# A change to a kernel

A Trainium2 kernel in Tile. Each change is traced through the code before it is run; then its result is given, and at the end why.

## The inputs

From the reference program:

~~~python
D_MODEL = 1024
BATCH = 1
SEQ = 1024
DEPTH = 1
HEAD_DIM = 64
H_NSA = 4
H_DIL = 6
H_SB = 6
DIL_PAIRS = ((128, 1), (512, 4), (2048, 16))
N_DIL_GROUPS = len(DIL_PAIRS)
H_PER_DIL = H_DIL // N_DIL_GROUPS
CMP_LEN = 32
CMP_STRIDE = 16
CMP_HIDDEN = 128
SEL_BLOCK = 64
SEL_TOPK = 16
WIN_NSA = 512
Q_BLOCK = 128
D_FF = 4 * D_MODEL
N_SOFTMAX_HEADS = H_NSA + H_DIL
RMS_EPS = 1e-6
NEG_INF = -1e30
FORCE_BONUS = 1e4
NSA_Q_W = H_NSA * HEAD_DIM
NSA_KV_W = 6 * HEAD_DIM
NSA_GATE_W = 3 * H_NSA
DIL_W = 3 * H_DIL * HEAD_DIM
SB_W = 3 * H_SB * HEAD_DIM
D_PROJ = NSA_Q_W + NSA_KV_W + NSA_GATE_W + DIL_W + SB_W
PROJ_SPLITS = (NSA_Q_W, NSA_Q_W + NSA_KV_W, NSA_Q_W + NSA_KV_W + NSA_GATE_W,
               NSA_Q_W + NSA_KV_W + NSA_GATE_W + DIL_W)
D_CAT = (H_NSA + H_PER_DIL + H_SB) * HEAD_DIM
kernel_name = 'hybrid_nsa_dilated_stickbreak_block'
_drawn_inputs = setup_inputs
def setup_inputs(seed: int = 0) -> dict:
    key = jax.random.key(seed)
    ks = jax.random.split(key, 12)
    f32 = jnp.float32
    def nrm(k, shape, fan_in):
        return jax.random.normal(k, shape, f32) * (fan_in ** -0.5)
    def gain(k, shape):
        return 1.0 + 0.02 * jax.random.normal(k, shape, f32)
    return {
        'x': jax.random.normal(ks[0], (BATCH, SEQ, D_MODEL), f32),
        'norm_mix': gain(ks[1], (DEPTH, D_MODEL)),
        'norm_mlp': gain(ks[2], (DEPTH, D_MODEL)),
        'w_in': nrm(ks[3], (DEPTH, D_MODEL, D_PROJ), D_MODEL),
        'qk_gain_nsa': gain(ks[4], (DEPTH, 4, HEAD_DIM)),
        'qk_gain_dil': gain(ks[5], (DEPTH, 2, HEAD_DIM)),
        'cmp_pe': 0.1 * jax.random.normal(ks[6], (DEPTH, 2, CMP_LEN, HEAD_DIM), f32),
        'cmp_w1': nrm(ks[7], (DEPTH, 2, CMP_LEN * HEAD_DIM, CMP_HIDDEN), CMP_LEN * HEAD_DIM),
        'cmp_w2': nrm(ks[8], (DEPTH, 2, CMP_HIDDEN, HEAD_DIM), CMP_HIDDEN),
        'w_out': nrm(ks[9], (DEPTH, D_CAT, D_MODEL), D_CAT),
        'w_up': nrm(ks[10], (DEPTH, D_MODEL, D_FF), D_MODEL),
        'w_down': nrm(ks[11], (DEPTH, D_FF, D_MODEL), D_FF),
    }
def setup_inputs(seed=0):
    import zlib
    import numpy as np
    out = dict(_drawn_inputs(seed))
    spreads = {}
    factors = {'norm_mix': 4.368,
     'norm_mlp': 3.256,
     'qk_gain_nsa': 8.0,
     'qk_gain_dil': 8.0,
     'cmp_pe': 3.781}
    for name, (base, spread) in spreads.items():
        noise = np.random.default_rng([zlib.crc32(name.encode()), seed]).standard_normal(out[name].shape)
        drawn = base * np.exp(spread * noise) if base else spread * noise
        out[name] = jnp.asarray(drawn.astype(out[name].dtype))
    for name, factor in factors.items():
        out[name] = (out[name] * factor).astype(out[name].dtype)
    return out
~~~

## The kernel

This version passes the check below. Parts that the changes do not touch are left out, as marked.

~~~python
from contextlib import ExitStack
import numpy as np
import concourse.bass as bass
import concourse.tile as tile
from concourse import mybir
from concourse._compat import with_exitstack
from concourse.masks import make_identity
F32 = mybir.dt.float32
F32R = mybir.dt.float32r
AF = mybir.ActivationFunctionType
OP = mybir.AluOpType
AX = mybir.AxisListType.X
S, D, HD, DFF = 1024, 1024, 64, 4096
NB = S // 128
EPS = 1e-6
WMAX = 268
SLOPES = [float(v) for v in np.exp2(-8.0 * np.arange(1, 11, dtype=np.float32) / np.float32(10)).astype(np.float32)]
A, B = slice(0, 64), slice(64, 128)
DIL_PAIRS = [((1, 0), (2, 0)), ((0, 0), (0, 1)), ((1, 1), (2, 1))]
def _w_in_groups():
    kv, gate, dil, sb = 256, 640, 652, 1804
    r = lambda c, n=64: list(range(c, c + n))
# ... lines 23 to 25 left out
    for p in range(3):
        for j, name in enumerate(('sbq', 'sbk', 'sbv')):
            groups[name, p] = r(sb + 384 * j + 128 * p, 128)
    for p, pair in enumerate(DIL_PAIRS):
        col = lambda j, u: r(dil + 384 * j + 128 * u[0] + 64 * u[1])
        groups['dqk', p] = [c for j in range(2) for u in pair for c in col(j, u)]
        groups['dv', p] = [c for u in pair for c in col(2, u)]
    return groups
W_GROUPS = _w_in_groups()
W_OFF = {}
_o = 0
for _k, _v in W_GROUPS.items():
    W_OFF[_k] = _o
    _o += 8 * len(_v)
@with_exitstack
def tile_trunk(ctx, tc, x, xT, w_in, w_out, w_up, w_down, cw1, cw2, small, t_nsa, t_dil, out):
    nc = tc.nc
    PS = bass.MemoryType.PSUM
    consts = ctx.enter_context(tc.tile_pool(name="consts", bufs=1))
    stat = ctx.enter_context(tc.tile_pool(name="stat", bufs=6))
    psum = ctx.enter_context(tc.tile_pool(name="psum", bufs=1, space=PS))
    dram = ctx.enter_context(tc.tile_pool(name="dram", bufs=1, space=bass.MemoryType.DRAM))
    def ps_dense():
        return psum.tile([128, 512], F32, tag="dense", bufs=2, name="pd")
    def ps_s():
        return psum.tile([128, 512], F32, tag="s", bufs=3, name="pscore")
    def ps_tp():
        return psum.tile([128, 512], F32, tag="tp", bufs=2, name="ptp")
    def ps_o():
        return psum.tile([128, 512], F32, tag="o", bufs=1, name="po")
    cat_d = dram.tile([768, S], F32, name="cat_d")
    xch = dram.tile([2, 2, 2, 512, 2], F32, name="xch")
    q_d, k_d, v_d = [dram.tile([6, 2, 128, S], F32, name=n) for n in ("q_d", "k_d", "v_d")]
    kl_d = dram.tile([6, 128, S], F32, name="kl_d")
    nq_d = dram.tile([4, 128, 512], F32, name="nq_d")
    q_r, k_r, v_r, kl_r = [t.bitcast(F32R) for t in (q_d, k_d, v_d, kl_d)]
    sm_t = consts.tile([128, 53], F32, name="sm_t")
    gains, g1, g2, peT = sm_t[:, 0:5], sm_t[:, 5:13], sm_t[:, 13:21], sm_t[:, 21:53]
    ident = consts.tile([128, 128], F32, name="ident")
    mhalf = consts.tile([128, 1], F32, name="mhalf")
    qg = consts.tile([128, 13], F32, name="qg")
    gates = consts.tile([128, NB, 12], F32, name="gates")
    rs = consts.tile([128, 6, NB], F32, name="rs")
    r_n, e_n, nr_n, e_p, r2 = rs[:, 0], rs[:, 1], rs[:, 2], rs[:, 3], rs[:, 4]
    kc_d = consts.tile([128, 64], F32R, name="kc_d")
    kc_l = consts.tile([64, 64], F32R, name="kc_l")
    v_c = consts.tile([64, 128], F32R, name="v_c")
    def put_hi(dst, src, g=None):
        if g is None:
            nc.scalar.copy(dst, src)
        else:
            nc.scalar.activation(dst, src, AF.Copy, scale=g)
    def put(dst_hi, dst_lo, src, g=None, pool=False):
        put_hi(dst_hi, src, g)
        if g is None:
            eng = nc.gpsimd if pool else nc.vector
            eng.tensor_tensor(dst_lo, src, dst_hi.bitcast(F32), op=OP.subtract)
        else:
            nc.vector.scalar_tensor_tensor(dst_lo, src, g, dst_hi.bitcast(F32), op0=OP.mult, op1=OP.subtract)
    actx = ExitStack()
    hctx = ExitStack()
    slots = actx.enter_context(tc.tile_pool(name="slots", bufs=11))
    ckp = actx.enter_context(tc.tile_pool(name="ck", bufs=10))
    ptp = actx.enter_context(tc.tile_pool(name="pT", bufs=3))
    tabs = actx.enter_context(tc.tile_pool(name="tabs", bufs=1))
    hpool = hctx.enter_context(tc.tile_pool(name="hT", bufs=1, side="right"))
    wpool = hctx.enter_context(tc.tile_pool(name="wpool", bufs=3, side="right"))
    stg = hctx.enter_context(tc.tile_pool(name="stg", bufs=6, side="right"))
    hT_hi = hpool.tile([128, 8, S], F32R, name="hT_hi")
    hT_lo = hpool.tile([128, 8, S], F32R, name="hT_lo")
    r_bc = hpool.tile([128, S], F32, name="r_bc")
    def slot(name, dt=F32R):
        return slots.tile([128, S], dt, tag="slot", name=name)
    def ck(name, dt=F32):
        return ckp.tile([128, 2 * WMAX], dt, tag="ck", name=name)
    def sg_t(name, dt=F32):
        return stg.tile([128, 2 * WMAX], dt, tag="stg", name=name)
    def load_w(key):
        if key[0] == 'w1':
            n, pieces, src, o0 = 128, 2, cw1[key[1]], 0
        else:
            n = len(W_GROUPS[key])
            pieces, src, o0 = 1 if n == 128 else 2, w_in, W_OFF[key]
        res = []
        for i in range(pieces):
            k = 8 if key[0] == 'w1' else 8 // pieces
            o = o0 + i * k * n
            hi = wpool.tile([128, 4 * WMAX], F32R, tag="whi", name="whi")
            lo = wpool.tile([128, 4 * WMAX], F32R, tag="wlo", name="wlo")
            m = k * n // 2
            for c in (0, m):
                raw = wpool.tile([128, 2 * WMAX], F32, tag="wraw", bufs=WRAW, name="wraw")[:, :m]
                nc.sync.dma_start(raw, src[:, o + c:o + c + m])
                put(hi[:, c:c + m], lo[:, c:c + m], raw, pool=True)
            res.append(tuple(t[:, :k * n].rearrange("p (k c) -> p k c", c=n) for t in (hi, lo)))
        return res
    def w_at(W, d, total=8):
        hi, lo = W[d * len(W) // total]
        return hi[:, d % (total // len(W))], lo[:, d % (total // len(W))]
    def by_residue(t):
        return t.rearrange("p (j u r) -> p j r u", j=2, r=4)
    def tokens(t, d, tb, perm):
        if not perm:
            return t[:, d, 128 * tb:128 * tb + 128]
        return by_residue(t[:, d])[:, tb // 4, tb % 4]
    clock = [0.0]
    pending = []
    WRAW = 2
    FLIP, START, END = 1.6, 5.0, 2.5
    SLOTS = 11
    live = [4]
    blocked = [False]
    class At:
        def __init__(self, t):
            self.t = t
    def take(n):
        while live[0] + n > SLOTS:
            blocked[0] = True
            yield None
        blocked[0] = False
        live[0] += n
    def free(n):
        live[0] -= n
    def later(delay, f):
        pending.append((clock[0] + delay, f))
    def run_due(all_=False):
        while pending and (all_ or pending[0][0] <= clock[0]):
            pending.pop(0)[1]()
    def tick(cost):
        clock[0] += cost
        run_due()
    def proj_tok(W, n, tb, perm):
        ps = ps_dense()
        for d in range(8):
            whi, wlo = w_at(W, d)
            for j, (a, b) in enumerate(((hT_hi, whi), (hT_hi, wlo), (hT_lo, whi))):
                nc.tensor.matmul(ps[:, :n], tokens(a, d, tb, perm), b,
                                 start=(d == 0 and j == 0), stop=(d == 7 and j == 2))
            yield 0.00128 * n
        return ps
    def proj_T_step(ps, W, half, d):
        cs = slice(512 * half, 512 * half + 512)
        whi, wlo = w_at(W, d)
        for j, (a, b) in enumerate(((whi, hT_hi), (wlo, hT_hi), (whi, hT_lo))):
            nc.tensor.matmul(ps, a, b[:, d, cs], start=(d == 0 and j == 0), stop=(d == 7 and j == 2))
    def proj_T(W, half):
        ps = ps_dense()
        for d in range(8):
            proj_T_step(ps, W, half, d)
            yield 0.65
        return ps
    def normed_blocks(W, n, nh, tb0, e_t, perm=False, scaled=0):
        xn, sq = sg_t("xn"), sg_t("sq")
        v = xn[:, :2 * n].rearrange("p (t c) -> p t c", t=2)
        sv = sq[:, :128 * nh].rearrange("p (t c) -> p t c", t=2)
        for i in range(2):
            ps = yield from proj_tok(W, n, tb0 + i, perm)
            nc.scalar.copy(v[:, i, :], ps[:, :n])
            nc.scalar.activation(sv[:, i], ps[:, :64 * nh], AF.Square)
        ss = stat.tile([128, 2, 4], F32, tag="hss", bufs=3, name="hss")
        s = ss[:, :, :nh]
        nc.vector.tensor_reduce(s, sv.rearrange("p t (h d) -> p t h d", d=64), axis=AX, op=OP.add)
        nc.vector.scalar_tensor_tensor(s, s, 1.0 / HD, e_t[:, tb0:tb0 + 2].unsqueeze(2).to_broadcast([128, 2, nh]),
                                       op0=OP.mult, op1=OP.add)
        nc.gpsimd.tensor_tensor(s, s, mhalf.unsqueeze(2).to_broadcast([128, 2, nh]), op=OP.pow)
        if scaled:
            nc.vector.tensor_copy(ss[:, :, nh:nh + scaled],
                                  r_n[:, tb0:tb0 + 2].unsqueeze(2).to_broadcast([128, 2, scaled]))
        m = nh + scaled
        for i in range(2):
            h4 = v[:, i, :64 * m].rearrange("p (h d) -> p h d", d=64)
            nc.vector.tensor_tensor(h4, h4, ss[:, i, :m].unsqueeze(2).to_broadcast([128, m, 64]), op=OP.mult)
        return v
    def pair_T(v2, c0):
        tp = ps_tp()
        for i in range(4):
            nc.tensor.transpose(tp[:, 128 * i:128 * i + 128], v2[i // 2][:, i % 2, c0:c0 + 128], ident)
        return tp
    w_ahead, w_keys = [], [('sbq', 0), ('sbk', 0), ('sbv', 0), ('sbq', 1), ('sbk', 1), 'kvc', ('sbv', 1), ('w1', 0),
                           ('dv', 0), ('w1', 1), ('dqk', 0), ('dqk', 1), ('dv', 1), ('dqk', 2), ('dv', 2),
                           ('sbq', 2), ('sbk', 2), ('sbv', 2), 'kv', 'q']
    def fetch_w():
        w_ahead.append(load_w(w_keys.pop(0)))
    def next_w():
        while w_keys and len(w_ahead) < 2:
            fetch_w()
        return w_ahead.pop(0)
    nc.sync.dma_start(sm_t, small)
    fetch_w()
    make_identity(nc, ident)
    ident_r, ahead = [consts.tile([128, 128], F32R, name=n) for n in ("ident_r", "ahead")]
    nc.scalar.copy(ident_r, ident)
    msk = hpool.tile([128, 128], F32, tag="diag", bufs=2, name="msk")
    nc.gpsimd.memset(msk, 0.0)
    nc.gpsimd.affine_select(out=msk, in_=msk, pattern=[[-1, 128]], base=0, channel_multiplier=1,
                            compare_op=OP.is_gt, fill=-1e30)
    nc.scalar.copy(ahead, msk)
    nc.vector.memset(mhalf, -0.5)
    ones = hpool.tile([128, 128], F32, name="ones")
    nc.vector.memset(ones, 1.0)
    pqk = [ps_dense(), ps_dense()], [ps_s(), ps_s()]
    Wqk = [w_ahead.pop(0)]
    for d in range(8):
        xr = slot("xr", F32)
        nc.sync.dma_start(xr, xT[128 * d:128 * d + 128])
        put(hT_hi[:, d], hT_lo[:, d], xr, g1[:, d:d + 1])
        if d == 0:
            Wqk.append(load_w(w_keys.pop(0)))
        for W, pp in zip(Wqk, pqk):
            for half in range(2):
                proj_T_step(pp[half], W, half, d)
        clock[0] += 2.6
        if d == 5:
            fetch_w()
    raw0 = [slot("raw0", F32) for _ in range(3)]
    ebc = slot("ebc", F32)
    for t, pp in zip(raw0, pqk):
        for half in range(2):
            nc.scalar.copy(t[:, 512 * half:512 * half + 512], pp[half])
    for tb in range(NB):
        xr = slot("xs", F32)
        nc.gpsimd.dma_start(xr, x[128 * tb:128 * tb + 128])
        nc.scalar.activation(ebc, xr, AF.Square, accum_out=r_n[:, tb:tb + 1])
    nc.vector.tensor_scalar(r_n, r_n, 1.0 / D, EPS, op0=OP.mult, op1=OP.add)
    nc.vector.tensor_scalar(e_n, r_n, EPS, None, op0=OP.mult)
    nc.gpsimd.tensor_tensor(r_n, r_n, mhalf.to_broadcast([128, NB]), op=OP.pow)
    nc.vector.tensor_scalar(nr_n, r_n, -1.0, None, op0=OP.mult)
    def spread(col, dst, q):
        tp = ps_tp()
        for i in range(4):
            dg = hpool.tile([128, 128], F32, tag="diag", bufs=2, name="diag")
            nc.vector.tensor_scalar(dg, ident, col[:, 4 * q + i:4 * q + i + 1], None, op0=OP.mult)
            nc.tensor.matmul(tp[:, 128 * i:128 * i + 128], ones, dg, start=True, stop=True)
        nc.scalar.copy(dst[:, 512 * q:512 * q + 512], tp)
    def spread_all():
        for q in range(2):
            spread(r_n, r_bc, q)
            spread(e_n, ebc, q)
    def residue_order():
        tp = ps_tp()
        for b in range(NB):
            nc.tensor.transpose(tp[:, b:b + 1], by_residue(ebc[0:1])[:, b // 4, b % 4], ident[0:1, 0:1])
        nc.vector.tensor_copy(e_p, tp[:, 0:NB])
    for h in range(10):
        src = gains[:, 0:1] if h < 4 else gains[:, 2:3]
        sl = SLOPES[6 + h] if h < 4 else SLOPES[h - 4] * (1 if h < 6 else 4)
        nc.vector.tensor_scalar(qg[:, h:h + 1], src, 0.125 / sl, None, op0=OP.mult)
    for p, pair in enumerate(DIL_PAIRS):
        for r, u in zip((A, B), pair):
            i = 4 + 2 * u[0] + u[1]
            nc.vector.tensor_copy(qg[r, 10 + p:11 + p], qg[r, i:i + 1])
    nsa = {}
    def nsa_kv(W_kv):
# ... lines 279 to 281 left out
        for half in range(2):
            v2 = []
            for tb0 in (4 * half, 4 * half + 2):
                v = yield from normed_blocks(W_kv, 268, 2, tb0, e_n, scaled=2)
                v2.append(v)
                ts = slice(tb0, tb0 + 2)
                for vt, c in ((v_s, 128), (v_w, 192)):
                    w = vt.rearrange("p (t c) -> p t c", t=8)[:, ts]
                    put(w[:, :, 0:64], w[:, :, 64:128], v[:, :, c:c + 64])
                for i in range(2):
                    nc.scalar.activation(gates[:, tb0 + i], v[:, i, 256:268], AF.Exp, scale=nr_n[:, tb0 + i:tb0 + i + 1])
                nc.vector.tensor_scalar(gates[:, ts], gates[:, ts], 1.0, None, op0=OP.add)
                nc.vector.reciprocal(gates[:, ts], gates[:, ts])
            def fin(half=half, v2=v2):
                cs = slice(512 * half, 512 * half + 512)
                tp = pair_T(v2, 0)
                for r, kd, kl in ((A, ks_d, ks_l), (B, kw_d, kw_l)):
                    put(kd[A, cs], kl[A, cs], tp[r], gains[r, 1:2])
                    put_hi(kd[B, cs], tp[r], gains[r, 1:2])
            later(6.0, fin)
    def nsa_q(W_q, half):
        v2 = []
        for i in range(2):
            v2.append((yield from normed_blocks(W_q, 256, 4, 4 * half + 2 * i, e_n)))
        if half == 0:
            yield from take(2)
        def fin(p):
            tp = pair_T(v2, 128 * p)
            if half == 0:
                t = nsa['q', 0, p] = slot("nq").rearrange("p (h t) -> p h t", h=2)
                t = [t[:, 0], t[:, 1]]
            else:
                t = [sg_t("tnq", F32R)[:, :512] for _ in range(2)]
            for i, r in ((0, A), (1, B)):
                put(t[i][A], t[i][B], tp[r], qg[r, 2 * p + i:2 * p + i + 1])
                if half == 1:
                    nc.sync.dma_start(nq_d[2 * p + i], t[i].bitcast(F32))
        for p in range(2):
            later(6.0, lambda p=p: fin(p))
    def compress(c, rawT, W):
        yield from take(3)
        R = slot("R", F32)
# ... lines 324 to 326 left out
        for par, o in ((0, A), (1, B)):
            src = bass.AP(tensor=base.tensor, offset=base.offset + par, ap=[base.ap[0], [2, 16], [16, 63]])
            pe = peT[o, 16 * c:16 * c + 16]
            nc.vector.tensor_tensor(Rv[o, :, 0:63], src, pe.unsqueeze(2).to_broadcast([64, 16, 63]), op=OP.add)
        Rs = [slot("Rs").rearrange("p (s n) -> p s n", s=2) for _ in range(2)]
        for t, src in zip(Rs, (R[:, 0:512], R[:, 512:1024])):
            put(t[:, 0], t[:, 1], src)
        free(1)
        yield 0.04
        return hidden(c, Rs, W)
    def hidden(c, Rs, W):
        for _ in range(12):
# ... lines 339 to 341 left out
        for l in range(16):
            R = Rs[l // 8][:, :, 64 * (l % 8):64 * (l % 8) + 64]
# ... lines 344 to 360 left out
        uh, ul, w2h, w2l = [cy[:, 64 * i:64 * i + 64] for i in range(4)]
        put(uh, ul, u)
        nc.sync.dma_start(w2, cw2[c])
        put(w2h, w2l, w2)
        def fin():
            pk = ps_s()
            nc.tensor.matmul(pk[:64, :64], uh, w2h, start=True, stop=False)
            nc.tensor.matmul(pk[:64, :64], uh, w2l, start=False, stop=False)
            nc.tensor.matmul(pk[:64, :64], ul, w2h, start=False, stop=True)
            if c == 1:
                put(v_c[:, 0:64], v_c[:, 64:128], pk[:64, :64])
            else:
                kx, kj, kss = cx[0:64, 192:256], cx[0:64, 256:320], cx[0:64, 320:321]
# ... lines 374 to 377 left out
                nc.vector.tensor_scalar(kx, kx, kss, None, op0=OP.mult)
                later(3.0, lambda: fin2(kx))
        later(5.0, fin)
    def fin2(kx):
        tp = ps_tp()
        nc.tensor.transpose(tp[:64, :64], kx, ident[:64, :64])
        put(kc_d[A], kc_l, tp[:64, :64], gains[A, 4:5])
        put_hi(kc_d[B], tp[:64, :64], gains[A, 4:5])
        later(4.0, lambda: done.add('cmp'))
    ntab = tabs.tile([128, 1217], F32, name="ntab")
    nc.sync.dma_start(ntab, t_nsa)
    dtab = tabs.tile([128, 512], F32, name="dtab")
    nc.sync.dma_start(dtab, t_dil)
    t_sel, t_edge, t_cmp, vm = ntab[:, 0:S], ntab[:, S:S + 128], ntab[:, S + 128:S + 192], ntab[:, S + 192:S + 193]
    def put_rows(dst, pair, cs, same, swapped):
        for t, first, step in ((same, A, 192 * S), (swapped, B, 64 * S)):
            base = dst[pair, 0, first, cs]
            ap = bass.AP(tensor=base.tensor, offset=base.offset, ap=[[step, 2]] + [list(e) for e in base.ap])
            nc.sync.dma_start(ap, t.bitcast(F32))
    def spill_qk(pair, j, cs, hi, lo):
        if j == 0:
            put_rows(q_d, pair, cs, hi, lo)
        else:
            put_rows(k_d, pair, cs, hi, hi)
            nc.sync.dma_start(kl_d[pair, :, cs], lo.bitcast(F32))
    def end_T(src, pair, j, half):
        cs = slice(512 * half, 512 * half + 512)
        t, hi, lo = sg_t("tq")[:, :512], sg_t("thi", F32R)[:, :512], sg_t("tlo", F32R)[:, :512]
        nc.vector.tensor_tensor(t, src, r_bc[:, cs], op=OP.mult)
        put(hi, lo, t, pool=True)
        spill_qk(pair, j, cs, hi, lo)
    def spill_T(W, pair, j, half):
        ps = yield from proj_T(W, half)
        end_T(ps, pair, j, half)
    def end_v(src, pair, half, perm):
        cs = slice(512 * half, 512 * half + 512)
        t = sg_t("vt")[:, :512]
        if not perm:
            nc.vector.tensor_tensor(t, src, r_bc[:, cs], op=OP.mult)
        else:
            s4, r4 = [a.rearrange("p (u r) -> p r u", r=4) for a in (src, r_bc[:, cs])]
            nc.vector.tensor_tensor(t.rearrange("p (r u) -> p r u", r=4), s4, r4, op=OP.mult)
        def fin():
            tp = ps_tp()
            for i in range(4):
                nc.tensor.transpose(tp[:, 128 * i:128 * i + 128], t[:, 128 * i:128 * i + 128], ident)
            tv = tp.rearrange("p (t c) -> p t c", t=4)
            for h in range(2):
                vs = sg_t("vs", F32R)
                w = vs[:, :512].rearrange("p (t c) -> p t c", t=4)
                put(w[:, :, 0:64], w[:, :, 64:128], tv[:, :, 64 * h:64 * h + 64])
                nc.sync.dma_start(v_d[pair, h, :, cs], vs[:, :512].bitcast(F32))
        later(2.5, fin)
    def spill_v(W, pair, perm, half):
        ps = yield from proj_T(W, half)
        end_v(ps, pair, half, perm)
    def spill_dqk(W, p, half):
# ... lines 435 to 437 left out
        for i in range(2):
            v2.append((yield from normed_blocks(W, 256, 4, 4 * half + 2 * i, e_p if perm else e_n, perm=perm)))
        def fin(j, g):
            tp = pair_T(v2, 128 * j)
            hi, lo = sg_t("thi", F32R)[:, :512], sg_t("tlo", F32R)[:, :512]
            put(hi, lo, tp, g)
            spill_qk(pair, j, slice(512 * half, 512 * half + 512), hi, lo)
        for j, g in ((0, qg[:, 10 + p:11 + p]), (1, gains[:, 3:4])):
            later(6.0, lambda j=j, g=g: fin(j, g))
    def load_heads(pair, half, heads=(0, 1)):
        qs, ks = slice(512 * half, 512 * half + 512), slice(0, 512 * half + 512)
        n = len(heads)
        hs = slice(heads[0], heads[0] + n)
        rows = [(A, B)[h] for h in heads]
        by_head = lambda d, cs: d[pair, hs, :, cs].rearrange("h p s -> p h s")
        halves = lambda t: t.rearrange("p (h s) -> p h s", h=2)
        if half == 0 and n == 2:
            q, k, v = [halves(slot(nm)) for nm in "qkv"]
            kl = ck("kl", F32R)[:, :512]
# ... lines 457 to 476 left out
    def scores(q, r, n, kd, kl, masked=False):
        ps = ps_s()
        w = 128 * kd.shape[1] if len(kd.shape) == 3 else kd.shape[1]
        o = ps[:, :w] if len(kd.shape) == 2 else ps[:, :w].rearrange("p (j c) -> p j c", c=128)
        cs = slice(128 * n, 128 * n + 128)
        nc.tensor.matmul(o, q[:, cs], kd, start=True, stop=False)
        if masked:
            nc.tensor.matmul(o[:, w - 128:w], ident_r, ahead, start=False, stop=False)
        nc.tensor.matmul(o, q[r, cs], kl, start=False, stop=True)
        return ps
    def biased(ps, w, table, slope, p, acc, prev):
        nc.vector.tensor_tensor_reduce(out=p, in0=ps[:, :w], in1=table, scale=-slope,
                                       scalar=3.0e38 if prev is None else prev,
                                       op0=OP.add, op1=OP.min, accum_out=acc)
    def expo(p, nm, acc):
        nc.scalar.activation(p, p, AF.Exp, bias=nm, scale=-1.0, accum_out=acc)
    def times(p, c):
        nc.vector.tensor_scalar(p, p, c, None, op0=OP.mult)
    def pv(segs):
# ... lines 496 to 506 left out
        held = {}
        def flip(grp):
            tp = ps_tp()
            hi = ptp.tile([128, 512], F32R, tag="pThi", name="pThi")
            lo = ptp.tile([128, 512], F32R, tag="pTlo", name="pTlo")
# ... lines 512 to 554 left out
    def fold(po, w=256):
        tmp = stat.tile([64, 512], F32, tag="otmp", bufs=2, name="otmp")[:, :w]
        nc.scalar.copy(tmp, po[B, :w])
        nc.vector.tensor_tensor(tmp, po[A, :w], tmp, op=OP.add)
        return tmp
    class Unit:
# ... lines 561 to 563 left out
        slots = 0
        def load(self):
            pass
        def end(self):
            pass
    class Nsa(Unit):
        def __init__(self, hp, n):
            self.hp, self.n, self.ent = hp, n, [[], []]
            tiles = 2 * (n + 1 + min(n + 1, 5))
            self.cost_a, self.cost_b = 0.107 * (tiles + 2), 0.215 * (tiles + 2)
            self.half, self.need = n // 4, ('cmp', 'q0') if n < 4 else ('q1',)
            self.slots = int(n == 4)
        def load(self):
            if self.slots:
                t = nsa['q', 1, self.hp] = slot("nq").rearrange("p (h t) -> p h t", h=2)
                hs = slice(2 * self.hp, 2 * self.hp + 2)
                nc.gpsimd.dma_start(t, nq_d.bitcast(F32R)[hs].rearrange("h p t -> p h t"))
        def end(self):
            if self.n % 4 == 3:
                free(1)
            if (self.hp, self.n) == (1, NB - 1):
                free(6)
# ... lines 586 to 614 left out
        def probs(self):
# ... lines 616 to 618 left out
            self.st = {h: stat.tile([128, 16], F32, tag="st", name="st") for h in hs}
# ... lines 620 to 627 left out
            for h in hs:
                pcs[h] = ckp.tile([128, 192], F32, tag="sm", bufs=4, name="pc")
# ... lines 630 to 635 left out
        def out(self):
            n, hp = self.n, self.hp
            po = yield from pv([(0, [((a[0], b[0]), a[1], a[2]) for a, b in zip(*self.ent)])])
            tmp = fold(po)
            dst = cat_d[128 * hp:128 * hp + 128, 128 * n:128 * n + 128]
            nc.sync.dma_start(dst.rearrange("(h d) t -> d h t", h=2), tmp.rearrange("p (h t) -> p h t", h=2))
    class Sb(Unit):
        def __init__(self, p, i, m):
            self.p, self.i, self.m = p, i, m
            tiles = 4 * m + 3
            self.cost_a, self.cost_b = 0.107 * tiles, 0.215 * tiles
            self.half, self.need = m // 2, (('sb', p, m // 2),)
            self.slots = 0 if i or m % 2 else 3 * (self.half + 1)
        def load(self):
            if self.slots:
                sb_heads[self.p, self.half] = load_heads(self.p, self.half)
        def end(self):
            if self.i == 1 and self.m % 2 == 1:
                free(3 * (self.half + 1))
# ... lines 655 to 674 left out
        def probs(self):
            self.head = sb_heads[self.p, self.half][self.i]
            self.a, self.after = [{}, {}], {}
            for c0 in (512, 0):
                for n in (2 * self.m, 2 * self.m + 1):
                    if c0 < 128 * (n + 1):
                        self.weights(n, c0)
                        yield 0.00084 * min(512, 128 * (n + 1) - c0)
        def out(self):
            m, v = self.m, self.head[3]
            order = [2 * m, 2 * m + 1] + list(reversed(range(2 * m)))
            po = yield from pv([(0, [((self.a[0].get(j), self.a[1][j]), v[:, 128 * j:128 * j + 128], 128)
                                     for j in order])])
            tmp = fold(po)
            row = 384 + 128 * self.p + 64 * self.i
            nc.sync.dma_start(cat_d[row:row + 64, 256 * m:256 * m + 256], tmp)
    sb_heads = {}
    class Dil(Unit):
        def __init__(self, h, half):
            self.h, self.half = h, half
            self.slots = 5 * (half + 1)
            self.need = (('dil', 0), ('dil', 1)) if h == 0 else (('dil', 1), ('dil', 2))
        def end(self):
            free(self.slots)
        def load(self):
            h, hd = self.h, {}
            hd[1], hd[2] = load_heads(3 + 2 * h, self.half)
            hd[0] = load_heads(4, self.half, (h,))[0]
            self.hd = hd
        def probs(self):
            h, half, hd = self.h, self.half, self.hd
            sl = [SLOPES[2 * g + h] for g in range(3)]
            self.stN, self.stP, self.oN, self.oP = [stat.tile([128, 4, 2], F32, tag="stx", bufs=8, name="stx")
                                                    for _ in range(4)]
            stN, stP = self.stN, self.stP
            acc_t = stat.tile([128, 4], F32, tag="dacc", bufs=2, name="dacc")
# ... lines 711 to 740 left out
            nc.sync.dma_start(dP.rearrange(res, r=4), stP)
            nc.sync.dma_start(self.oN, dP.rearrange(nat, p=128))
            q, k, kl, _, r = hd[0]
            for i in range(4):
                n = 4 * half + i
                if i % 2 == 0:
                    pn.append(ck("pn"))
                c0 = 128 * max(0, n - 1)
                w = 128 * (n + 1) - c0
# ... lines 750 to 753 left out
                yield 0.00042 * w * 2
            nc.sync.dma_start(dN.rearrange(nat, p=128), stN)
            nc.sync.dma_start(self.oP, dN.rearrange(res, r=4))
        def coef(self, st, ot):
            c = stat.tile([128, 3, 4], F32, tag="dcoef", bufs=4, name="dcoef")
# ... lines 759 to 770 left out
        def out(self):
# ... lines 772 to 775 left out
            for ro in range(4):
                times(pp[ro], cP[:, ro:ro + 1])
                keys = ((1, 0), (2, 0)) if half == 0 else ((1, 0), (1, 1), (2, 1), (2, 0))
                segs.append((128 * ro, [((pp[ro, g, kb],), hd[g][3][:, 512 * kb + 128 * ro:512 * kb + 128 * ro + 128], 128)
                                        for g, kb in keys]))
            po = yield from pv(segs)
            nc.scalar.copy(cat.rearrange("p (u r) -> p r u", r=4), fold(po, 512).rearrange("p (r u) -> p r u", r=4))
            segs = []
            for i0 in (0, 2):
# ... lines 785 to 794 left out
                keys = [m] + ([m - 1] if m else []) + [m + 1]
                segs.append((128 * i0, [((blk[0].get(b), blk[1].get(b)), hd[0][3][:, 128 * b:128 * b + 128], 128)
                                        for b in keys]))
            po = yield from pv(segs)
            nc.vector.tensor_tensor(cat, cat, fold(po, 512), op=OP.add)
            nc.sync.dma_start(cat_d[256 + 64 * h:320 + 64 * h, 512 * half:512 * half + 512], cat)
    late = {}
    def open_late():
        hctx.close()
        late['xh', 0] = ctx.enter_context(tc.tile_pool(name="xh0", bufs=1, side="right"))
        late['mp'] = ctx.enter_context(tc.tile_pool(name="mlp", bufs=2, side="right"))
    def open_half(half):
        xh = late['xh', half]
        acc = late['acc', half] = xh.tile([128, 4, D], F32, name="acc")
        late['h2', half] = [xh.tile([128, 8, 512], F32R, name=n) for n in ("h2_hi", "h2_lo")]
        for tb in range(4):
            t0 = 512 * half + 128 * tb
            nc.sync.dma_start(acc[:, tb], x[t0:t0 + 128])
    def load_rows(src, rows, c0, hi, lo):
        raw = late['mp'].tile([128, 512], F32, tag="raw", bufs=4, name="raw")
        nc.sync.dma_start(raw, src[rows, c0:c0 + 512])
        put(hi, lo, raw, pool=True)
    NP = DFF // 256
    OUT_PAIRS = ((3, 4), (5, 2), (0, 1))
    out_rows = [(w_out, pr) for pr in OUT_PAIRS]
    down_rows = [(w_down, (2 * i, 2 * i + 1)) for i in range(NP)]
    row_q = [(src, pr, nh) for src, pr in out_rows + down_rows[:-1] + out_rows + down_rows[-1:] + down_rows
             for nh in range(2)]
    rows_ahead = []
    def fetch_rows():
        if row_q:
            src, pr, nh = row_q.pop(0)
            w = []
            for f in pr:
                hi, lo = [late['mp'].tile([128, 512], F32R, tag=t, bufs=4, name=t) for t in ("wdhi", "wdlo")]
                load_rows(src, slice(128 * f, 128 * f + 128), 512 * nh, hi, lo)
                w.append((hi, lo))
            rows_ahead.append(w)
    def hid_tiles(pool=None):
        return [(pool or late['mp']).tile([128, 512], F32R, tag=t, bufs=4, name=t) for t in ("hidhi", "hidlo")]
    def down(half, hids, scaled=False, after=None):
        acc = late['acc', half]
        for nh in range(2):
            os_ = slice(512 * nh, 512 * nh + 512)
            w = rows_ahead.pop(0)
            for tb in range(4):
                cs = slice(128 * tb, 128 * tb + 128)
                ps = ps_dense()
                k, last = 0, 3 * len(hids) - 1
                for (hh, hl), (wh, wl) in zip(hids, w):
                    for a, b in ((hh, wh), (hh, wl), (hl, wh)):
# ... lines 846 to 852 left out
                else:
                    nc.vector.tensor_tensor(acc[:, tb, os_], ps, acc[:, tb, os_], op=OP.add)
                if after is not None:
                    after(nh, tb)
            fetch_rows()
    def load_cat(half, pr):
        res = []
        for kc in pr:
            hi, lo = hid_tiles(late.get('cat') if half else None)
            load_rows(cat_d, slice(128 * kc, 128 * kc + 128), 512 * half, hi, lo)
            res.append((hi, lo))
        return res
    last_of = {(5, 2): 8, (0, 1): 0}
    def out_proj(half):
        cat = load_cat(half, OUT_PAIRS[0])
        for pr in OUT_PAIRS[1:] + (None,):
            while half == 0 and pr is not None and left[0] > last_of[pr]:
                yield None
            if left[0] == 0:
                phase[0] = 1
            nxt = load_cat(half, pr) if pr else None
            yield from down(half, cat)
            cat = nxt
    def ln2(half):
        acc, (h2_hi, h2_lo) = late['acc', half], late['h2', half]
        r = r2[:, 4 * half:4 * half + 4]
        for tb in range(4):
            for nh in range(2):
                junk = late['mp'].tile([128, 512], F32, tag="sqr", bufs=2, name="junk")
# ... lines 882 to 887 left out
        for d in range(8):
            tp = ps_tp()
            for i in range(4):
                nc.tensor.transpose(tp[:, 128 * i:128 * i + 128], acc[:, i, 128 * d:128 * d + 128], ident)
            put(h2_hi[:, d], h2_lo[:, d], tp, g2[:, d:d + 1])
            yield 0.43
    def load_up(f):
        hi, lo = [late['mp'].tile([128, D], F32R, tag=t, bufs=2, name=t) for t in ("uphi", "uplo")]
        for c in (0, 512):
            load_rows(w_up, slice(128 * f, 128 * f + 128), c, hi[:, c:c + 512], lo[:, c:c + 512])
        return hi, lo
    def up(half, U, hids):
# ... lines 900 to 902 left out
        for d in range(8):
            ds = slice(128 * d, 128 * d + 128)
            for j, (a, b) in enumerate(((uhi, h2_hi), (ulo, h2_hi), (uhi, h2_lo))):
                nc.tensor.matmul(ps, a[:, ds], b[:, d], start=(d == 0 and j == 0), stop=(d == 7 and j == 2))
            yield 0.65
        h = late['mp'].tile([128, 512], F32, tag="sqr", bufs=2, name="sqr")
        nc.scalar.activation(h, ps, AF.Relu)
        nc.vector.tensor_tensor(h, h, h, op=OP.mult)
        hh, hl = hid_tiles()
        put(hh, hl, h)
        hids.append((hh, hl))
    def mlp(half):
        def store(nh, tb):
            t0 = 512 * half + 128 * tb
            os_ = slice(512 * nh, 512 * nh + 512)
            nc.sync.dma_start(out[t0:t0 + 128, os_], late['acc', half][:, tb, os_])
        U = load_up(0)
        hids = []
        for fp in range(NP + 1):
            nxt = []
            if fp < NP:
                for i in range(2):
                    f = 2 * fp + i
                    V = load_up(f + 1) if f + 1 < 2 * NP else None
                    yield from up(half, U, nxt)
                    U = V
            if fp > 0:
                yield from down(half, hids, True, store if fp == NP else None)
            hids = nxt
            yield None
    def until(g, n):
        for c in g:
            if c is None:
                n -= 1
                if n == 0:
                    return
            else:
                yield c
    done = set()
    left = [0]
    def flag(*keys):
        later(0.0, lambda: done.update(keys))
    def beside(main, side, n=1):
        for c in main:
            yield c
            for _ in range(n if side is not None else 0):
                next(side, None)
    def filler():
        W = next_w()
        for half in range(2):
            ps = yield from proj_T(W, half)
            nc.scalar.copy(raw0[2][:, 512 * half:512 * half + 512], ps)
        spread_all()
        residue_order()
        free(1)
        for half in range(2):
            cs = slice(512 * half, 512 * half + 512)
            for j in range(2):
                end_T(raw0[j][:, cs], 0, j, half)
            end_v(raw0[2][:, cs], 0, half, False)
        free(3)
        later(8.0, lambda: done.update((('sb', 0, 0), ('sb', 0, 1))))
        for j in range(2):
            W = next_w()
            for half in range(2):
                yield from spill_T(W, 1, j, half)
        W = next_w()
        yield from take(1)
        rawT = slot("rawT", F32)
        for half in range(2):
            cs = slice(512 * half, 512 * half + 512)
            ps = yield from proj_T(W, half)
            nc.vector.tensor_tensor(rawT[:, cs], ps, r_bc[:, cs], op=OP.mult)
        for c, (pair, perm) in enumerate(((1, False), (3, DIL_PAIRS[0][0][0] > 0))):
            W = next_w()
            side = yield from compress(c, rawT, next_w())
            for half in range(2):
                yield from beside(spill_v(W, pair, perm, half), side, 2)
            yield from beside(side, None)
            if c == 0:
                flag(('sb', 1, 0), ('sb', 1, 1))
        free(1)
        for p in range(3):
            perm = DIL_PAIRS[p][0][0] > 0
            W = next_w()
            for half in range(2):
                yield from spill_dqk(W, p, half)
            if p > 0:
                W = next_w()
                for half in range(2):
                    yield from spill_v(W, 3 + p, perm, half)
            flag(('dil', p))
        for j in range(3):
            W = next_w()
            for half in range(2):
                yield from (spill_T(W, 2, j, half) if j < 2 else spill_v(W, 2, False, half))
        flag(('sb', 2, 0), ('sb', 2, 1))
        yield from nsa_kv(next_w())
        W = next_w()
        yield from nsa_q(W, 0)
        later(4.0, lambda: done.add('q0'))
        yield from nsa_q(W, 1)
        done.add('q1')
        while pending:
            yield None
        open_late()
# ... lines 1009 to 1011 left out
        t = clock[0]
        while clock[0] < t + 10.0 and left[0]:
            yield None
        yield from out_proj(0)
# ... lines 1016 to 1018 left out
    ss2 = consts.tile([128, 16], F32, name="ss2")
    fl = filler()
    more = [True]
    def step():
        if not more[0]:
            run_due(True)
            return None
        try:
            c = next(fl)
        except StopIteration:
            more[0] = False
            return None
        if c is not None:
            tick(c)
            fill_left[phase[0]] -= c
        return c
    def fill(t):
        while t > 0:
            c = step()
            if c is None:
                return
            t -= c
    LEAD, WAIT, LEAST, MOST = 0.3, 10.0, 0.4, 4.0
# ... lines 1042 to 1044 left out
    def spend(cost, half):
        tick(cost)
        units_left[half] -= cost
        debt[0] += cost * min(MOST, max(LEAST, fill_left[phase[0]] / max(units_left[half], 1.0)))
        while debt[0] > 0:
            c = step()
            if c is None:
                debt[0] = 0.0
            else:
                debt[0] -= c
# ... lines 1055 to 1057 left out
    units += [Nsa(hp, n) for hp in range(2) for n in range(4)]
    left[0] = len(units)
    units += [Nsa(hp, n) for hp in range(2) for n in range(4, NB)]
    units += [Sb(p, i, m) for p in range(2) for i in range(2) for m in range(2, 4)]
    units += [Dil(0, 1), Dil(1, 1)]
    units += [Sb(2, i, m) for i in range(2) for m in range(2, 4)]
    def is_done(u):
        return all(k in done for k in u.need)
    def prefetch(u):
        if u.ready_at is None and is_done(u) and live[0] + u.slots <= SLOTS:
            live[0] += u.slots
            u.load()
            u.ready_at = clock[0] + WAIT
    def ready(u):
        while not is_done(u) and not blocked[0]:
            if step() is None and not blocked[0]:
                run_due(True)
        prefetch(u)
        if u.ready_at is None:
            return False
        fill(u.ready_at - clock[0])
        return True
    def drive(g, half):
        for c in g:
            if isinstance(c, At):
                fill(c.t - clock[0])
            else:
                spend(c, half)
    def probs(u):
        u.start = clock[0] + START
        yield from u.probs()
        u.start = max(u.start, clock[0] + END)
    def both(a, b):
        ga, gb = probs(a), b.out()
        fa = fb = 0.0
        at = b.start
        while ga is not None or gb is not None:
            use_a = gb is None or (ga is not None and (fa / a.cost_a <= fb / b.cost_b + LEAD or clock[0] < at))
            if not use_a:
                fill(at - clock[0])
            try:
                c = next(ga if use_a else gb)
            except StopIteration:
                if use_a:
# ... lines 1102 to 1113 left out
    def run(u, nxt):
        ahead = nxt is not None and not isinstance(nxt, Dil) and ready(nxt)
        if ahead and not isinstance(u, Dil):
            both(nxt, u)
            u.end()
# ... lines 1119 to 1121 left out
        u.end()
        if nxt is not None:
            while not ahead:
                if step() is None:
                    run_due(True)
                ahead = ready(nxt)
            drive(probs(nxt), nxt.half)
# ... lines 1129 to 1131 left out
    drive(probs(units[0]), 0)
    for i, u in enumerate(units):
        for v in units[i + 1:i + 3]:
            prefetch(v)
        run(u, units[i + 1] if i + 1 < len(units) else None)
        if u.half == 0:
            left[0] -= 1
    while more[0]:
        step()
    run_due(True)
    actx.close()
    late['xh', 1] = ctx.enter_context(tc.tile_pool(name="xh1", bufs=1))
    open_half(1)
    late['cat'] = ctx.enter_context(tc.tile_pool(name="cat1", bufs=4))
    for c in until(mlp0, 1):
        pass
    for g in (out_proj(1), mlp0, ln2(1), mlp(1)):
        for c in g:
            pass
def _tables():
    neg = np.float32(-1e30)
    t = np.arange(128)[:, None]
    def bias(d, ok):
        return np.where(ok, -d, neg).astype(np.float32)
    d = t - np.arange(S)[None] + 896
    de = t - np.arange(128)[None] + 512
    dc = t - 16 * (np.arange(64)[None] - 56) - 31
    nsa = [bias(d, d >= 0), bias(de, de < 512), bias(dc, dc >= 0), (t >= 31).astype(np.float32)]
    d0 = t - np.arange(256)[None] + 128
    dil = [bias(d0, (d0 >= 0) & (d0 <= 128)), bias(d0, (d0 >= 0) & (d0 % 4 == 0))]
    return np.ascontiguousarray(np.concatenate(nsa, axis=1)), np.ascontiguousarray(np.concatenate(dil, axis=1))
def kernel(x, norm_mix, norm_mlp, w_in, qk_gain_nsa, qk_gain_dil, cmp_pe, cmp_w1, cmp_w2, w_out, w_up, w_down):
    import concourse.bacc as _bacc
    from concourse.bass_utils import run_bass_kernel_spmd as _run
    (x, norm_mix, norm_mlp, w_in, gn, gd, pe, cw1, cw2, w_out, w_up, w_down) = [
        np.ascontiguousarray(a)[0] for a in (x, norm_mix, norm_mlp, w_in, qk_gain_nsa, qk_gain_dil, cmp_pe, cmp_w1,
                                             cmp_w2, w_out, w_up, w_down)]
    two = lambda a, b: np.concatenate([a, b])[:, None]
    small = np.concatenate([two(gn[0], gn[0]), two(gn[2], gn[3]), two(gd[0], gd[0]), two(gd[1], gd[1]),
                            two(gn[1], gn[1]), norm_mix.reshape(8, 128).T, norm_mlp.reshape(8, 128).T,
# ... lines 1172 to 1181 left out
    args = [nc.dram_tensor(n, a.shape, mybir.dt.from_np(a.dtype), kind="ExternalInput").ap() for n, a in arrays.items()]
    args.append(nc.dram_tensor("out_0_dram", (S, D), F32, kind="ExternalOutput").ap())
# ... lines 1184 to 1188 left out
~~~

## The check

Each version is built for the chip and then run in the instruction-level simulator with its race detector on. The run must end, and the outputs must be finite and agree with the reference within bounds. A version can fail by a data race, a semaphore race, a deadlock, NaN or inf, wrong values, a read of memory that it has not written, or a refusal by the build. The simulator fills memory that was never written with NaN and refuses most reads of bytes that still belong to an earlier tile. Tile gives a tile its slot at its first write; tiles of one tag take their slots in the order in which the code first writes them, while other ready work may be reordered; a deadlock over slots is found when the kernel is built.

## Change 1, to the kernel above

~~~diff
--- before.py
+++ after.py
@@ -106,19 +106,33 @@
         else:
             n = len(W_GROUPS[key])
             pieces, src, o0 = 1 if n == 128 else 2, w_in, W_OFF[key]
-        res = []
+        res, parts = [], []
+        k = 8 if key[0] == 'w1' else 8 // pieces
         for i in range(pieces):
-            k = 8 if key[0] == 'w1' else 8 // pieces
             o = o0 + i * k * n
             hi = wpool.tile([128, 4 * WMAX], F32R, tag="whi", name="whi")
             lo = wpool.tile([128, 4 * WMAX], F32R, tag="wlo", name="wlo")
             m = k * n // 2
-            for c in (0, m):
-                raw = wpool.tile([128, 2 * WMAX], F32, tag="wraw", bufs=WRAW, name="wraw")[:, :m]
-                nc.sync.dma_start(raw, src[:, o + c:o + c + m])
-                put(hi[:, c:c + m], lo[:, c:c + m], raw, pool=True)
+            parts += [(o + c, hi[:, c:c + m], lo[:, c:c + m]) for c in (0, m)]
             res.append(tuple(t[:, :k * n].rearrange("p (k c) -> p k c", c=n) for t in (hi, lo)))
-        return res
+        def load(part):
+            m = part[1].shape[1]
+            raw = wpool.tile([128, 2 * WMAX], F32, tag="wraw", bufs=2, name="wraw")[:, :m]
+            nc.sync.dma_start(raw, src[:, part[0]:part[0] + m])
+            return raw
+        raws = [load(p) for p in parts[:2]]
+        def split():
+            for i, (_, hi, lo) in enumerate(parts):
+                put(hi, lo, raws[i], pool=True)
+                if i + 2 < len(parts):
+                    raws.append(load(parts[i + 2]))
+                if i % 2:
+                    yield
+        return res, split()
+    def end_load(w):
+        for _ in w[1]:
+            pass
+        return w[0]
     def w_at(W, d, total=8):
         hi, lo = W[d * len(W) // total]
         return hi[:, d % (total // len(W))], lo[:, d % (total // len(W))]
@@ -130,7 +144,7 @@
         return by_residue(t[:, d])[:, tb // 4, tb % 4]
     clock = [0.0]
     pending = []
-    WRAW = 2
+    DMA, SB0 = 4, 12
     FLIP, START, END = 1.6, 5.0, 2.5
     SLOTS = 11
     live = [4]
@@ -148,6 +162,7 @@
         live[0] -= n
     def later(delay, f):
         pending.append((clock[0] + delay, f))
+        pending.sort(key=lambda e: e[0])
     def run_due(all_=False):
         while pending and (all_ or pending[0][0] <= clock[0]):
             pending.pop(0)[1]()
@@ -204,14 +219,17 @@
     w_ahead, w_keys = [], [('sbq', 0), ('sbk', 0), ('sbv', 0), ('sbq', 1), ('sbk', 1), 'kvc', ('sbv', 1), ('w1', 0),
                            ('dv', 0), ('w1', 1), ('dqk', 0), ('dqk', 1), ('dv', 1), ('dqk', 2), ('dv', 2),
                            ('sbq', 2), ('sbk', 2), ('sbv', 2), 'kv', 'q']
-    def fetch_w():
-        w_ahead.append(load_w(w_keys.pop(0)))
+    def fetch_w(wait=DMA):
+        w = load_w(w_keys.pop(0))
+        w_ahead.append(w)
+        for i in (1, 2):
+            later(i * wait, lambda: next(w[1], None))
     def next_w():
         while w_keys and len(w_ahead) < 2:
             fetch_w()
-        return w_ahead.pop(0)
+        return end_load(w_ahead.pop(0))
     nc.sync.dma_start(sm_t, small)
-    fetch_w()
+    Wqk = [end_load(load_w(w_keys.pop(0)))]
     make_identity(nc, ident)
     ident_r, ahead = [consts.tile([128, 128], F32R, name=n) for n in ("ident_r", "ahead")]
     nc.scalar.copy(ident_r, ident)
@@ -224,13 +242,12 @@
     ones = hpool.tile([128, 128], F32, name="ones")
     nc.vector.memset(ones, 1.0)
     pqk = [ps_dense(), ps_dense()], [ps_s(), ps_s()]
-    Wqk = [w_ahead.pop(0)]
     for d in range(8):
         xr = slot("xr", F32)
         nc.sync.dma_start(xr, xT[128 * d:128 * d + 128])
         put(hT_hi[:, d], hT_lo[:, d], xr, g1[:, d:d + 1])
         if d == 0:
-            Wqk.append(load_w(w_keys.pop(0)))
+            Wqk.append(end_load(load_w(w_keys.pop(0))))
         for W, pp in zip(Wqk, pqk):
             for half in range(2):
                 proj_T_step(pp[half], W, half, d)
@@ -961,7 +978,7 @@
                 end_T(raw0[j][:, cs], 0, j, half)
             end_v(raw0[2][:, cs], 0, half, False)
         free(3)
-        later(8.0, lambda: done.update((('sb', 0, 0), ('sb', 0, 1))))
+        later(SB0, lambda: done.update((('sb', 0, 0), ('sb', 0, 1))))
         for j in range(2):
             W = next_w()
             for half in range(2):
~~~

### Trace

1. Hunks in order.
- `load_w`: the `whi`/`wlo` tiles (pool `wpool`, bufs=3) are declared first. The first two `wraw` DMAs (bufs=2) are issued at once. The `put` calls and later DMAs move into the generator `split`. `end_load` drains it.
- `WRAW` is removed; `DMA, SB0 = 4, 12` is added.
- `later` sorts `pending` by due time, for every caller.
- `fetch_w` schedules two `next(w[1], None)` calls at +4 and +8; `next_w` ends with `end_load`.
- `Wqk` is built from `end_load(load_w(...))`, in two places.
- The `('sb', 0, *)` flag is delayed by 12 instead of 8.

2. `split` by hand. For `('sbq', 0)`: n=128, pieces=1, k=8, m=512, two parts at c=0 and 512. Both raws load, i=0 and i=1 put, and the yield follows i=1. For `'kv'`: n=268, k=4, m=536=2·WMAX, four parts. i=0 puts raw0 and loads raw2; i=1 puts raw1, loads raw3 and yields; i=2 and i=3 put. Columns and source offsets `o + c` equal the old ones. Each third raw is written after the put that frees its slot. Space is unchanged, with two `wraw` slots as before. Is any weight read before its put? Every consumer gets `W` through `end_load`, which runs `for _ in w[1]`, so the puts are written first.

3. Is `WRAW` still used? Its one printed use is replaced by `bufs=2`. `DMA` is defined before `def fetch_w(wait=DMA)`. Both names resolve on the printed lines.

4. Can a new load take `wraw` while an earlier load's raws are unread? Prologue: sbq0 and sbk0 are drained at once. At d=5 the clock is 15.6, `fetch_w` issues two DMAs for sbv0 (both slots) and defers the puts to 19.6. The prologue adds to `clock[0]` without `run_due`, so at 20.8 the puts are still unwritten. The first line of `filler` is `W = next_w()`: `len(w_ahead)` is 1, so `fetch_w` issues two DMAs for sbq1, the third and fourth live `wraw` tiles. Only then does `end_load` write the puts of sbv0. The sbq1 DMAs sit on the sync queue without a slot until those puts finish. This is a deadlock only if the puts depend on something behind the DMAs.

5. What do the sbv0 puts need? Their raws, issued earlier on sync, and a `whi`/`wlo` slot: sbq0 and sbk0 hold two, sbv0 takes the third. They run on ScalarE (`put_hi`) and GpSimd (`pool=True`). Nothing of theirs is on the sync queue behind the sbq1 DMAs. Write order within each tag stays sbv0 then sbq1. No cycle forms at this point.

6. The same question in steady state. In `next_w` the fetch and the `end_load` are adjacent, so no instruction lies between the new DMAs and the old puts. For a four-part current load X whose timers have not fired, the tag order would be X0, X1, Y0, Y1, X2, X3. Y0 and Y1 take the slots freed by X0 and X1, and X2 needs a slot that only Y's puts free. Tile releases a slot from all accessors and may reorder ready work, yet `whi` first writes go in code order: X's second piece (fed by X2) precedes Y's `hi`. That would be a cycle. So the timer at +4 must fire for every four-part load before the following `next_w`.

7. Which loads have four parts? `'w1'` (pieces=2), `'dqk'` (n=256), `'kv'` (268) and `'q'` (256). `'kvc'` is defined in the left-out lines of `_w_in_groups`; it is consumed by `proj_T`, whose [128, 512] output takes a stationary operand of exactly 128 columns, which gives one piece. A load is fetched by one `next_w` and drained by the following one. The gap matters where two calls are close, in the compress loop:
`W = next_w()` then `side = yield from compress(c, rawT, next_w())`. The argument is evaluated with no yield in between, so the clock does not move.

8. The key order through that loop. Calls: 1 returns sbv0 (fetches sbq1), 2 returns sbq1 (sbk1), 3 returns sbk1 (kvc), 4 returns kvc (sbv1), 5 returns sbv1 and fetches `('w1', 0)`, 6 fetches `('dv', 0)` and returns `('w1', 0)`. Calls 5 and 6 are the adjacent pair for c=0. At call 5, `w1` issues raws X0, X1, with timers at +4 and +8. At call 6, with the clock unchanged, `len(w_ahead)` is 1, so `load_w(('dv', 0))` issues Y0, Y1 before `end_load` runs. Then `split` for `w1` writes put X0, load X2, put X1, load X3, put X2, put X3. The `wraw` order is exactly X0, X1, Y0, Y1, X2, X3 of step 6.

9. The cycle in full. With two slots: X0, X1 are resident. Put X0 frees a slot, which goes to Y0 because tiles of one tag are first written in code order; put X1 frees the other, which goes to Y1. X2 needs a slot. Y0 is freed by its put into the `whi` tile of dv0. That put is written at +4 on the clock, after the put of X2 into the second `whi` piece of `w1`. The `whi` order is sbv1, w1 piece 0, w1 piece 1, dv0, so dv0's first write cannot precede piece 1's first write, which reads X2. X2 waits on Y0's release, Y0's put waits behind piece 1's write, and that write waits on X2. Any reordered put of dv0 still breaks the tag order. The cycle is fixed by code order and holds on every schedule.

10. Did the old code have it? There each raw was followed at once by its put, so no raw stayed unread across a second load; the order was X0..X3, Y0, Y1. The fault is new. The pair for c=1 repeats it: call 7 returns dv0 and fetches `('w1', 1)`, call 8 fetches `('dqk', 0)` before `w1` is drained.

11. The other four-part loads. dqk0 to dqk1: `spill_dqk` yields 2·2·2·8·0.328 ≈ 21 clock units between calls, past both timers. `'kv'` is fetched before two `spill_v` halves, 10.4 units, also past +8. These close on the clock.

12. The sort in `later`. The key is `e[0]` only, so lambdas are never compared, and the sort is stable. `flag` uses delay 0.0 and now jumps ahead of pending `fin` calls of delay 2.5 or 6.0, which it formerly followed in list order. `flag(('dil', p))` directly after `spill_dqk` or `spill_v` can mark data done before its spill to `v_d`, `q_d` is written; `prefetch` could then load unwritten DRAM. Whether it does depends on the unit order and clock, in part in the left-out lines 1042 to 1044 and 1055 to 1057. Likewise `later(4.0, ... 'q0')` now fires before the 6.0 `fin` that sets `nsa['q', 0, p]`; the reader is in the left-out `branch`, and `ready_at` adds `WAIT` = 10 for a unit prefetched then, which covers the gap. `SB0` = 12 only delays a flag past its 2.5 `fin`.

13. Weighing. The slot cycle over `wraw` and `whi` at the first `('w1', 0)` load is certain from the printed lines, and a deadlock over slots is found when the kernel is built, before any simulation. The early flags of step 12 are possible reads of unwritten DRAM, met only at run time, or a Python lookup error during tracing if a unit runs too soon; both rank lower. The forecast is a deadlock reported by the build.

Verdict before the run: it deadlocks (chance of passing: 7 in 100).

### Result

The version deadlocked.

~~~text
DeadlockException: Deadlock detected!
Tile wraw_797 (needed by I-798, InstDMACopy from kernel.py::121) is waiting for a slot of tag 'wraw' (without tag= or offset=, a tile's tag is its name) of pool 'wpool' (bufs=2); all of that tag's slots are held by wraw_791, wraw_793.
If the tiles on a line above must be live at the same time, raise bufs= for their tag or give some of them another tag.
  line 1201, in kernel: with tile.TileContext(nc) as tc:
~~~

## Trying a fix

Steps 8 and 9 found it: `wraw_797` (DMA `I-798`) waits while `wraw_791` and `wraw_793` hold both slots. `next_w` must drain before it fetches. Step 12's slip is mended too: `flag` and `'q0'` must stay behind pending `fin` calls despite the sort.

~~~diff
--- before.py
+++ after.py
@@ -226,7 +226,8 @@
             later(i * wait, lambda: next(w[1], None))
     def next_w():
-        while w_keys and len(w_ahead) < 2:
+        w = end_load(w_ahead.pop(0))
+        if w_keys:
             fetch_w()
-        return end_load(w_ahead.pop(0))
+        return w
     nc.sync.dma_start(sm_t, small)
     Wqk = [end_load(load_w(w_keys.pop(0)))]
@@ -959,5 +960,6 @@
     left = [0]
     def flag(*keys):
-        later(0.0, lambda: done.update(keys))
+        due = max([clock[0]] + [e[0] for e in pending])
+        pending.append((due, lambda: done.update(keys)))
     def beside(main, side, n=1):
         for c in main:
@@ -1018,5 +1020,5 @@
         W = next_w()
         yield from nsa_q(W, 0)
-        later(4.0, lambda: done.add('q0'))
+        flag('q0')
         yield from nsa_q(W, 1)
         done.add('q1')
~~~

Only one load is ever undrained, so the `wraw` and `whi` orders match the old passing code, and `w_ahead` still holds one load at each call. Flags take the last due time in `pending`, so the spills come first. Two deferred DMAs and their timers remain as the change meant. The remaining risk is a shifted order of `fin` calls or units against slots in left-out lines, which weighs less than the closed cycle. Chance of passing: 77 in 100.

The patched version passed the check.

The pass confirms that draining in `next_w` before fetching removes the slot cycle; the patched version was not run on a chip. This cures the fault and keeps the split load. It gives up issuing the next load's first DMAs ahead of the current load's leftover puts. "must stay behind pending `fin` calls" is not shown, as no run tested the flag hunks alone. `done.add('q1')`, as before the change, still precedes the `fin` calls that write `nq_d`.

## Why change 1 failed

The rule comes from the check's text: tiles of one tag are first written in the order in which the code writes them. With two `wraw` slots, a later load may not place its two raw tiles in that order ahead of an earlier load's remaining raw tiles when its own puts can come only after the puts of those tiles. The later load then holds both slots, and neither side can go on. A load whose raw tiles are all placed already, such as `('sbv', 0)` in step 5, closes no such cycle although its puts are still to come.

Before the change each `put` stood directly after its DMA, so no raw stayed unread across two loads.

On a chip. The build stops while the instructions are being ordered, so no program exists and nothing reaches a chip.

The trace in hindsight. Steps 8 and 9 decided it, with the order X0, X1, Y0, Y1, X2, X3 at the adjacent `next_w` pair, and both hold. Step 7 inferred one piece for `'kvc'` from its use, its definition being left out. Step 12 rested on left-out lines for whether an early flag does harm. The patched version keeps the sort and places the `flag` keys and `'q0'` behind the pending calls, so its pass does not settle that question.

To carry over. When a change separates a staged load's DMAs from the instructions that read them, list the tag's first-write order across successive fetch calls, above all where the clock does not advance between them. Where the next load's reads come only after this load's, check that a load with more parts than `bufs` has placed all its staging tiles before the next load's tiles can fill the slots. Draining it fully, as the patch does, is one way to ensure this.
